# A change to a kernel

A Trainium2 kernel in raw Bass. Each change is traced through the code before it is run; then its result is given, and at the end why.

## The inputs

From the reference program:

~~~python
D_MODEL = 1024
BATCH = 1
SEQ = 512
DEPTH = 1
DEC_BATCH = 1
DEC_SEQ = 64
PAST_LEN = 512
CHUNK = 64
MIX_WIDTH = D_MODEL
R_WIDTH = MIX_WIDTH // 2
R_HEAD = 64
R_HEADS = R_WIDTH // R_HEAD
DECAY_LORA = 64
AAA_LORA = 64
GATE_LORA = 128
R_PROJ = 3 * R_WIDTH + DECAY_LORA + AAA_LORA + GATE_LORA
R_GN_EPS = R_HEAD * 1e-5
M_WIDTH = MIX_WIDTH - R_WIDTH
M_HEADDIM = 64
M_HEADS = M_WIDTH // M_HEADDIM
M_GROUPS = 2
M_STATE = 64
CONV_W = 4
CONV_DIM = M_WIDTH + 2 * M_GROUPS * M_STATE
M_PROJ = M_WIDTH + CONV_DIM + M_HEADS
IN_PROJ = R_PROJ + M_PROJ
N_KEYS = 128
N_EXPERTS = N_KEYS * N_KEYS
P_HEADS = 8
P_QDIM = 256
P_TOPK = 16
PEER_BLOCK = 256
NORM_EPS = 1e-6
kernel_name = 'hymba_rwkv7_mamba2_peer_stream_step'
~~~

The reference program's inputs, by name, type and shape:

~~~text
x_prompt: float32 [1, 512, 1024]
x_sample: float32 [1, 64, 1024]
state_rwkv_shift: float32 [1, 1, 1792]
state_rwkv_wkv: float32 [1, 1, 8, 64, 64]
state_mamba_conv: float32 [1, 1, 3, 768]
state_mamba_ssm: float32 [1, 1, 8, 64, 64]
norm1_w: float32 [1, 1024]
w_in: float32 [1, 1024, 3080]
rwkv_mu: float32 [1, 1792]
rwkv_w0: float32 [1, 512]
rwkv_w2: float32 [1, 64, 512]
rwkv_a0: float32 [1, 512]
rwkv_a2: float32 [1, 64, 512]
rwkv_g2: float32 [1, 128, 512]
rwkv_k_k: float32 [1, 512]
rwkv_k_a: float32 [1, 512]
rwkv_r_k: float32 [1, 8, 64]
rwkv_ln_w: float32 [1, 512]
rwkv_ln_b: float32 [1, 512]
mamba_conv_w: float32 [1, 4, 768]
mamba_conv_b: float32 [1, 768]
mamba_dt_bias: float32 [1, 8]
mamba_A_log: float32 [1, 8]
mamba_D: float32 [1, 8]
mamba_norm_w: float32 [1, 512]
w_out: float32 [1, 1024, 1024]
norm2_w: float32 [1, 1024]
peer_w_q: float32 [1, 1024, 2048]
peer_sub_keys: float32 [1, 2, 128, 128]
peer_u: float32 [1, 16384, 1024]
peer_v: float32 [1, 16384, 1024]
final_norm_w: float32 [1024]
~~~

## The kernel

This version passes the check below. Parts that the changes do not touch are left out, as marked.

~~~python
from collections import namedtuple
from contextlib import ExitStack
import numpy as np
import concourse.bass as bass
from concourse import mybir
F32 = mybir.dt.float32
F32R = mybir.dt.float32r
U32 = mybir.dt.uint32
ALU = mybir.AluOpType
ACT = mybir.ActivationFunctionType
AX_X = mybir.AxisListType.X
P = 128
D_MODEL = 1024
SEQ = 512
DEC_SEQ = 64
TOK = SEQ + DEC_SEQ
HALF = TOK // 2
DT = D_MODEL // P
R_WIDTH = 512
M_WIDTH = 512
HEADS = 8
HD = 64
# ... lines 23 to 29 left out
N_KEYS = 128
# ... lines 31 to 42 left out
LEVELS = 6
HALF_T = 64
JJ = 4
NG = N_KEYS // JJ
# ... lines 47 to 59 left out
def shape_constants():
# ... lines 61 to 74 left out
    for n in range(LEVELS):
        b = 1 << n
        low = (s // (2 * b) == t // (2 * b)) & (s // b > t // b)
        c[:, C_LEV + HALF_T * n:C_LEV + HALF_T * (n + 1)] = (low | (s == t)) if n else low
        if n == 0:
            high = (s // 2 == t // 2) & (t > s)
# ... lines 81 to 86 left out
def three_products(pe, out, ah, al, bh, bl, first, last):
    pe.matmul(out, ah, bh, start=first, stop=False)
    pe.matmul(out, ah, bl, start=False, stop=False)
    return pe.matmul(out, al, bh, start=False, stop=last)
class Acts:
    def __init__(self, core, ctx, name, x=None):
        self.x = core.sb(name + "_x", [P, DT, TOK], ctx=ctx) if x is None else x
        self.hi = core.sb(name + "_hi", [P, DT, TOK], F32R, ctx=ctx)
        self.lo = core.sb(name + "_lo", [P, DT, TOK], F32R, ctx=ctx)
class Core:
    def __init__(self, nc, ctx, a):
        self.nc, self.ctx, self.a = nc, ctx, a
# ... lines 99 to 103 left out
        self.x_in = [self.sem(f"x_in{n}") for n in range(4)]
        self.norm_sems = [self.sem("norm_" + n) for n in
                          ("squared", "summed", "added", "rooted", "scaled", "high", "low")]
        self.wout_loaded = [self.sem(f"wout_loaded{n}") for n in range(4)]
        self.wout_high, self.wout_low = self.sem("wout_high"), self.sem("wout_low")
        self.o_high, self.o_low = self.sem("o_high"), self.sem("o_low")
        self.chains = {name: Chain(self.sem(name + "_chain")) for name in ("pe", "act", "pool", "dve")}
    def sb(self, name, shape, dt=F32, ctx=None):
        return (ctx or self.ctx).enter_context(self.nc.sbuf_tensor(name, shape, dt))
# ... lines 113 to 117 left out
    def bank(self, n):
        return self.psum[:, n % 8, :]
# ... lines 120 to 129 left out
class Gemm:
    def __init__(self, core, ctx, name, acts, count, dram, banks=(0, 1, 2, 3)):
        self.ring = len(banks) // 2
        self.acts = acts
        self.core, self.count, self.dram, self.banks = core, count, dram, banks
        self.raw = core.sb(name + "_raw", [P, 3, DT * P], ctx=ctx)
        self.wh = core.sb(name + "_wh", [P, self.ring, DT * P], F32R, ctx=ctx)
        self.wl = core.sb(name + "_wl", [P, self.ring, DT * P], F32R, ctx=ctx)
        self.loaded = [core.sem(f"{name}_loaded{n}") for n in range(3)]
        self.high = core.sem(name + "_high")
        self.low = core.sem(name + "_low")
        self.done = core.sem(name + "_done")
        self.taken = core.sem(name + "_taken")
    def load(self, sp, c):
        if c >= 3:
            sp.wait_ge(self.low, c - 2)
        sp.dma_start(self.raw[:, c % 3, :], self.dram[c]).then_inc(self.loaded[c % 3], 16)
    def split_high(self, act, c):
        act.wait_ge(self.loaded[c % 3], 16 * (c // 3 + 1))
        if c >= self.ring:
            act.wait_ge(self.done, c - self.ring + 1)
        act.activation(self.wh[:, c % self.ring, :], self.raw[:, c % 3, :], ACT.Copy).then_inc(self.high, 1)
    def split_low(self, eng, c):
        eng.wait_ge(self.high, c + 1)
        eng.tensor_tensor(self.wl[:, c % self.ring, :], self.raw[:, c % 3, :],
                           self.wh[:, c % self.ring, :].bitcast(F32), ALU.subtract).then_inc(self.low, 1)
    def multiply(self, pe, c):
        self.can_multiply(pe, c)
        for half in range(2):
            for dt in range(DT):
                ins = self.product(pe, c, half, dt)
        ins.then_inc(self.done, 1)
    def multiply_half(self, pe, c, half, norm=None):
        if half == 0:
            self.can_multiply(pe, c)
        for dt in range(DT):
            if norm:
                pe.wait_ge(norm.low, norm.b16 + half * DT + dt + 1)
            ins = self.product(pe, c, half, dt)
        if half:
            ins.then_inc(self.done, 1)
    def can_multiply(self, pe, c):
        pe.wait_ge(self.low, c + 1)
        if c >= self.ring:
            pe.wait_ge(self.taken, c - self.ring + 1)
    def product(self, pe, c, half, dt):
        cols, w = slice(half * HALF, (half + 1) * HALF), slice(dt * P, (dt + 1) * P)
# ... lines 177 to 180 left out
class HalfNorm:
    def __init__(self, core, ctx, name, acts, which, bank):
        self.core, self.acts, self.which, self.b = core, acts, which, bank
# ... lines 184 to 187 left out
        self.squared, self.summed, _, self.rooted, self.scaled, self.high, self.low = core.norm_sems
        self.b16, self.b18, self.b2 = which * 2 * DT, which * 2 * (DT + 1), which * 2
    def x(self, half, dt):
        return self.acts.x[:, dt, half * HALF:(half + 1) * HALF]
    def act_square(self, act, half, dt):
        n = half * DT + dt
        if n >= 4:
            act.wait_ge(self.summed, self.b16 + n - 3)
        act.activation(self.sq[:, n % 4], self.x(half, dt), ACT.Square).then_inc(self.squared, 1)
    def pe_sum(self, pe, half, dt):
        n = half * DT + dt
        pe.wait_ge(self.squared, self.b16 + n + 1)
# ... lines 200 to 205 left out
    def act_high(self, act, half, dt):
        act.wait_ge(self.scaled, self.b18 + half * (DT + 1) + dt + 2)
        act.activation(self.acts.hi[:, dt, half * HALF:(half + 1) * HALF], self.y[:, (half * DT + dt) % 4],
                       ACT.Copy).then_inc(self.high, 1)
# ... lines 210 to 213 left out
    def dve_scale(self, dve, half, dt):
        n = half * DT + dt
        if n >= 4:
            dve.wait_ge(self.low, self.b16 + n - 3)
# ... lines 218 to 220 left out
    def dve_low(self, dve, half, dt):
        n, cols = half * DT + dt, slice(half * HALF, (half + 1) * HALF)
        dve.wait_ge(self.high, self.b16 + n + 1)
        dve.tensor_tensor(self.acts.lo[:, dt, cols], self.y[:, n % 4], self.acts.hi[:, dt, cols].bitcast(F32),
                          ALU.subtract).then_inc(self.low, 1)
# ... lines 226 to 229 left out
                self.dve_scale(dve, half, dt)
            if dt:
                self.dve_low(dve, half, dt - 1)
class AddNorm(HalfNorm):
# ... lines 234 to 239 stand in the diff
        if dt >= 3:
# ... lines 241 to 247 stand in the diff
            dve.wait_ge(self.added, half * (DT - 2) + dt - 1)
        dve.tensor_tensor(self.slot(half, 0), self.slot(half, 0), self.slot(half, dt), ALU.add).then_inc(self.added, 1)
    def pe_sums(self, pe, half):
        o = self.core.psum[:, self.b + half, 0:HALF]
        pe.wait_ge(self.added, (half + 1) * (DT - 2))
        pe.matmul(o, self.core.ones[:, :], self.slot(half, 0), start=True, stop=False)
        pe.wait_ge(self.squared, self.b16 + (half + 1) * DT)
        pe.matmul(o, self.core.ones[:, :], self.slot(half, DT - 1), start=False, stop=True).then_inc(self.summed, 1)
    def act_root(self, act, half):
# ... lines 257 to 262 stand in the diff
        self.rows = core.sb("param_rows", [P, 8, R_WIDTH], ctx=ctx)
        self.heads_row = core.sb("mamba_D", [P, HEADS], ctx=ctx)
        self.wout = core.same_place("wout_hi_b", [P, DT * P])
        self.w2_g2 = core.sb("w2_g2", [P, 2, R_WIDTH], ctx=ctx)
        self.w2, self.g2 = self.w2_g2[:, 0, :], self.w2_g2[:, 1, :]
        self.loaded = core.sem("mix_params_in")
    def load(self, sp, a):
        for dst, src in ((self.cst[:, :], a["consts"]), (self.rows[:, :, :], a["rows"]),
                         (self.heads_row[:, :], a["mamba_D"]), (self.w2[:, :], a["w2"]), (self.g2[:, :], a["g2"])):
            sp.dma_start(dst, src).then_inc(self.loaded, 16)
class TileRows:
# ... lines 274 to 281 left out
    def load_pm(self, sp, a, i, part):
        tok, T, rc, xc = TILES[i]
        sp.dma_start(self.pm[:, i % 2, part, 0:T], a["pm"][:, part, rc:rc + T]).then_inc(self.pm_in[i % 2], 16)
# ... lines 285 to 291 left out
def project_in(core, following, tiles):
    nc, a = core.nc, core.a
    with ExitStack() as ctx:
        acts = Acts(core, ctx, "in")
        norm = HalfNorm(core, ctx, "n1", acts, 0, 4)
# ... lines 297 to 323 left out
        with nc.Block() as block:
            @block.sync
            def _(sp):
                for n in range(4):
                    sp.dma_start(acts.x[:, 2 * n:2 * n + 2, :], a["x"][:, 2 * n:2 * n + 2]).then_inc(core.x_in[n], 16)
# ... lines 329 to 373 left out
            def _(pool):
# ... lines 375 to 378 left out
                pool.wait_ge(norm.low, norm.b16 + DT)
# ... lines 380 to 382 left out
            def _(pe):
# ... lines 384 to 387 left out
                for dt in range(DT):
                    pe.wait_ge(norm.low, norm.b16 + dt + 1)
# ... lines 390 to 398 left out
            def _(act):
# ... lines 400 to 402 left out
                for dt in range(DT):
                    act.wait_ge(core.x_in[dt // 2], 16)
# ... lines 405 to 426 left out
                for c in range(-1, NCT - 1):
                    act.wait_ge(gemm.done, c + 2)
# ... lines 429 to 459 left out
                    else:
# ... lines 461 to 464 left out
                        act.activation(out[:, c % 3, HALF:TOK], a1, ACT.Silu).then_inc(gemm.taken, 1)
# ... lines 466 to 468 left out
            def _(dve):
# ... lines 470 to 472 left out
                for dt in range(DT):
                    norm.dve_scale(dve, 0, dt)
                    if dt == DT - 2:
                        dve.wait_ge(gemm.low, 1)
# ... lines 477 to 483 left out
                for c in range(RT):
# ... lines 485 to 495 left out
                    dve.scalar_tensor_tensor(out=out[:, c % 3, 0:RWIN], in0=tmp[:, 0, 0:RWIN], scalar=mu[:, c:c + 1],
                                             in1=row[:, 1:], op0=ALU.mult, op1=ALU.add).then_inc(mixed, 1)
                    dve.wait_ge(mixed, c + 1)
                for x in range(XT_):
# ... lines 500 to 510 left out
                    dve.scalar_tensor_tensor(out=tmp[:, 1, :], in0=row[:, 3:3 + XWIN], scalar=cw[:, x, 3:4],
                                             in1=tmp[:, 0, :], op0=ALU.mult, op1=ALU.add).then_inc(conved, 1)
# ... lines 513 to 515 left out
def tile_parts():
    parts = [(name, 0) for name in ("A1", "A2", "A2b", "A3", "A4", "A5")]
    between = {1: ("C1", "Y1", "S1", "A1"), 2: ("C2", "A2", "Y2", "A2b", "S2"), 3: ("C3", "A3", "Y3", "S3"),
               4: ("A4", "C4"), 5: ("A5",)}
    for i in range(NT):
        parts.append(("B1", i))
        for n in range(1, last_level(i) + 1):
            parts.append((f"L{n}", i))
            for name in between.get(n, ()):
                j = i + {"A": 1, "Y": 0, "S": 0, "C": -1}[name[0]]
                if 0 <= j < NT:
                    parts.append((name, j))
        parts.append(("B5", i))
    return parts + [(f"C{n}", NT - 1) for n in range(1, 5)]
def last_level(i):
# ... lines 531 to 537 stand in the diff
    for part, i in tile_parts():
        one = {
            "A1": [("k", "act"), ("w", "dve"), ("a", "dve"), ("r", "act"), ("v", "act"), ("g", "act"),
                   ("mb", "act"), ("mx", "act"), ("mz", "act")],
# ... lines 542 to 547 left out
            "S2": [("rb0", "dve"), ("rb1", "dve")],
            "S3": [("rk0", "act"), ("rk1", "act")],
            "B5": [("y", "act"), ("om", "act"), ("u", "act"), ("o", "act"), ("s", "dve")],
            "C4": [("or", "act")],
# ... lines 552 to 558 stand in the diff
            n = int(part[1])
            one = [(f"q{n}{e}", "dve" if n < LEVELS else "act") for e in range(2)] + pieces[:1]
            one += [(f"x{n}{e}", "act") for e in range(2)] + pieces[1:]
            one += {1: [("yo0", "dve"), ("yo1", "dve")], 2: [("yd", "dve")], 3: [("st", "dve")]}.get(n, [])
        jobs += [(name, NT - 1 if name.startswith("wo") else i, taker) for name, taker in one]
    return jobs
class Banks:
    def __init__(self, core, jobs):
        self.core = core
        self.done = core.sem("banks_done")
        self.taken = {"act": core.sem("banks_taken_act"), "dve": core.sem("banks_taken_dve")}
        self.number, self.order, count = {}, [], {"act": 0, "dve": 0}
        for n, (name, i, taker) in enumerate(jobs):
# ... lines 572 to 574 left out
    def start(self, pe, name, i):
# ... lines 576 to 578 left out
        return self.core.bank(n)
    def finish(self, ins):
        ins.then_inc(self.done, 1)
    def get(self, eng, name, i):
        n = self.number[name, i]
        eng.wait_ge(self.done, n + 1)
        return self.core.bank(n)
    def took(self, ins, name, i):
# ... lines 587 to 593 stand in the diff
            return core.sb(name, list(shape), dt, ctx)
        cst, rows, heads_row, w2, g2 = params.cst, params.rows, params.heads_row, params.w2, params.g2
        wout_lo_a = core.same_place("wout_lo_a", [P, DT * P])
        kr = sb("k_r_tok", P, 2, HEADS, HD)
# ... lines 598 to 677 left out
            names = " ".join("abc"[0:len(ap.shape) - 1])
            return ap.rearrange(f"p {names} -> p ({names})")
        o_lo = rows_of_tile.o_lo
        w_raw = [flat(pm_in[:, :, :, :])[:, DT * HALF:DT * HALF + DT * P], flat(dab[:, :, :])]
# ... lines 682 to 687 stand in the diff
            if c == 0:
                a_over(act, LAST)
            if c == 1:
                job_done(act, "g", LAST)
            if c == 2:
                job_done(act, "yd", LAST)
            if c == 3:
                job_done(act, "st", LAST)
            if c >= 4:
                job_done(act, f"wo{2 * (c - 4) + 1}", LAST)
            act.wait_ge(core.wout_loaded[c % 2], 16 * (c // 2 + 1))
            act.activation(w_hi[c % 4], w_raw[c % 2], ACT.Copy).then_inc(core.wout_high, 1)
        def out_split_low(dve, c):
            dve.wait_ge(core.wout_high, c + 1)
            dve.tensor_tensor(w_lo[c % 4], w_raw[c % 2], w_hi[c % 4].bitcast(F32), ALU.subtract).then_inc(core.wout_low, 1)
        def out_piece(pe, p):
            c, part = p // 2, p % 2
            if p < 2:
                pe.wait_ge(core.o_low, 4 * (p + 1))
            if part == 0:
                pe.wait_ge(core.wout_low, c + 1)
            o = b.start(pe, f"wo{p}", LAST)[:, 0:HALF]
            for dt in range(4 * part, 4 * part + 4):
                w = slice(dt * P, (dt + 1) * P)
                ins = three_products(pe, o, w_hi[c % 4][:, w], w_lo[c % 4][:, w], o_hi[:, dt], o_lo[:, dt],
                                     dt == 4 * part, dt == 4 * part + 3)
            b.finish(ins)
        def out_add(dve, p):
            c, part = p // 2, p % 2
            x = om[:, c, 0:HALF]
            if part:
                b.wait_taken(dve, f"wo{p - 1}", LAST)
            else:
                dve.wait_ge(core.x_in[c // 2], 32)
            o = b.get(dve, f"wo{p}", LAST)[:, 0:HALF]
            b.took(dve.tensor_tensor(x, o, x, ALU.add), f"wo{p}", LAST)
        def b_over(eng, i):
            b.wait_taken(eng, "s", i)
            b.wait_taken(eng, "om", i)
# ... lines 727 to 757 left out
        with nc.Block() as block:
            @block.sync
            def _(sp):
                def load(i):
                    for n in range(2):
                        rows_of_tile.load_pm(sp, a, i, slice(n * RT // 2, (n + 1) * RT // 2))
                    rows_of_tile.load_xbc_dt(sp, a, i)
                    rows_of_tile.load_z(sp, a, i)
                def out_load(c):
                    sp.dma_start(w_raw[c % 2], a["w_out"][c]).then_inc(core.wout_loaded[c % 2], 16)
                def out_loads(sp):
                    b.wait_taken(sp, "mz", LAST - 1)
                    out_load(0)
                    job_done(sp, "cst1", LAST)
                    out_load(1)
                    for n in range(4):
                        sp.wait_ge(core.o_low, 2 * n + 2)
                        sp.dma_start(om[:, 2 * n:2 * n + 2, 0:HALF], a["x"][:, 2 * n:2 * n + 2, 0:HALF]).then_inc(
                            core.x_in[n], 16)
# ... lines 777 to 782 stand in the diff
                sp.dma_start(ht[:, 3, :, :], a["ssm_in"]).then_inc(sample_in, 16)
                for i, (tok, T, rc, xc) in enumerate(TILES):
                    if i == LAST - 1:
                        out_loads(sp)
                    b_over(sp, i)
                    if i + 2 < NT:
                        load(i + 2)
# ... lines 790 to 795 left out
            def _(pe):
# ... lines 797 to 888 left out
                def b1(i, tok, T, rc, xc):
# ... lines 890 to 899 left out
                    if T == P:
                        lo, hi = slice(0, HALF_T), slice(HALF_T, P)
# ... lines 902 to 958 left out
                def join(i, tok, T, rc, xc):
                    lo, hi = slice(0, HALF_T), slice(HALF_T, P)
# ... lines 961 to 972 left out
                def b5(i, tok, T, rc, xc):
# ... lines 974 to 976 left out
                    cols = [slice(h * HD, (h + 1) * HD) for h in range(HEADS)]
# ... lines 978 to 981 left out
                    def pick(o, lhs, rhs, h, first, last):
                        return pe.matmul(o[0:T, cols[h]], lhs[0:T, h % 2, h // 2, 0:T], rhs[0:T, h, :],
                                         start=first, stop=last, skip_group_check=True)
                    def to_state(o, lhs, rhs, first):
                        for h in range(HEADS):
                            q, e = h // 2, h % 2
                            ins = pe.matmul(o[e * HD:(e + 1) * HD, q * HD:(q + 1) * HD], lhs[0:T, cols[h]],
# ... lines 989 to 993 left out
                    o = b.start(pe, "y", i)
                    for q in range(4):
                        pair_state(o, aT, q, q == 0)
# ... lines 997 to 1002 stand in the diff
                    u = b.start(pe, "u", i)
                    o = b.start(pe, "o", i)
                    for q in range(4):
# ... lines 1006 to 1010 left out
                    b.wait_taken(pe, "y", i)
                    for e in range(2):
                        b.wait_taken(pe, f"x{last}{e}", i)
# ... lines 1014 to 1020 stand in the diff
                        b.wait_taken(pe, f"rb{e}", i)
                    for h in range(HEADS):
                        ins = pick(o, rb, us, h, False, True)
# ... lines 1024 to 1031 left out
                def c1(i, tok, T, rc, xc):
                    for p in out_pieces("C1", i):
                        out_piece(pe, p)
# ... lines 1035 to 1042 left out
            def _(act):
# ... lines 1044 to 1084 left out
                def b1(i, tok, T, rc, xc):
# ... lines 1086 to 1091 left out
                    if i == LAST:
                        a_over(act, LAST)
                        b.wait_taken(act, "or", 2)
                        b.wait_taken(act, "om", 2)
                        for dt in range(DT):
                            act.activation(o_hi[:, dt], om[:, dt, 0:HALF], ACT.Copy).then_inc(core.o_high, 1)
# ... lines 1098 to 1109 left out
                def join(i, tok, T, rc, xc):
                    lo, hi = slice(0, HALF_T), slice(HALF_T, P)
# ... lines 1112 to 1205 left out
            def _(dve):
# ... lines 1207 to 1232 left out
                def a2(i, tok, T, rc, xc):
                    dve.wait_ge(ksq, i + 1)
                    dve.tensor_reduce(small[0:T, 0, :], t0[0:T], AX_X, ALU.add).then_inc(knorm_in, 1)
# ... lines 1236 to 1239 left out
                    STT(out=km[0:T], in0=t0[0:T], scalar=1.0, in1=kt[0:T], op0=ALU.add, op1=ALU.mult).then_inc(kmod, 1)
# ... lines 1241 to 1253 left out
                def a4(i, tok, T, rc, xc):
# ... lines 1255 to 1262 left out
                    dve.tensor_reduce(bonus2[0:T, i % 2, :], t1[0:T], AX_X, ALU.add).then_inc(bonus_sum, 1)
# ... lines 1264 to 1279 left out
                def b1(i, tok, T, rc, xc):
# ... lines 1281 to 1287 left out
                    for e in range(2):
# ... lines 1289 to 1294 left out
                        TT(x, x, bc(cst[0:T, C_IDB:C_IDB + HALF_T], 1, [T, 12, HALF_T]), ALU.add).then_inc(first_rdy, 1)
# ... lines 1296 to 1303 left out
                def level(n):
                    def run(i, tok, T, rc, xc):
                        for e in range(2):
                            in_blocks(f"q{n}{e}", i, T, pq[0:T, e], C_LEV + n * HALF_T)
                        if i == LAST and n == 1:
                            b.wait_taken(dve, "mz", LAST)
# ... lines 1310 to 1318 left out
                        if n == 4:
# ... lines 1320 to 1322 left out
                            TS(msmall[0:T, 2, 0:2], msmall[0:T, 1, 0:2], 1.0 / 256, NORM_EPS, ALU.mult,
                               ALU.add).then_inc(mnorm_in, 1)
# ... lines 1325 to 1355 left out
                def c1(i, tok, T, rc, xc):
# ... lines 1357 to 1363 left out
                    link(dve.tensor_reduce(small_b[0:T, 2, :], t1[0:T], AX_X, ALU.add))
                    TS(small_b[0:T, 4, :], small_b[0:T, 2, :], 1.0 / HD, GN_EPS, ALU.mult, ALU.add).then_inc(gnorm_in, 1)
                def c3(i, tok, T, rc, xc):
                    dve.wait_ge(gnorm, i + 1)
                    dve.reciprocal(small_b[0:T, 6, :], small_b[0:T, 5, :]).then_inc(ginv, 1)
                    if i == NT - 1:
                        scale_outputs(dve, link, i, T)
                        for p in out_pieces("C1", i):
                            out_add(dve, p)
                def c4(i, tok, T, rc, xc):
                    for p in out_pieces("C4", i):
                        out_add(dve, p)
                run_parts({"A1": a1, "A2": a2, "A2b": a2b, "A3": a3, "A4": a4, "A5": a5, "Y1": y1, "Y2": y2, "Y3": y3, "B1": b1, "S1": s1, "S2": s2, "B5": b5, "C1": c1, "C3": c3, "C4": c4,
                           **{f"L{n}": level(n) for n in range(1, LEVELS)}})
# ... lines 1378 to 1395 stand in the diff
        def load(sp, c):
            if c >= 4:
                sp.wait_ge(w_low, DT + c - 3)
            sp.dma_start(raw(c), a["w_out"][c]).then_inc(loaded[c % 4], 16)
        def split_high(act, c):
            act.wait_ge(loaded[c % 4], 16 * (c // 4 + 1 + (4 if c % 4 < 2 else 0)))
            act.activation(wh(c), raw(c), ACT.Copy).then_inc(w_high, 1)
        def split_low(eng, c):
# ... lines 1404 to 1485 stand in the diff
def route_jobs(nq):
    jobs, h = [], 0
    for c in range(nq):
# ... lines 1489 to 1493 left out
def route(core, norm, gemm, jobs, sel, numbers, keys, gelu, gelu_sent, sel_out):
    nc, a = core.nc, core.a
    with ExitStack() as ctx:
        def sb(name, *shape, dt=F32):
            return core.sb(name, list(shape), dt, ctx)
        NC = 2 * P_HEADS
        job_of_q = {n: j for j, (kind, n) in enumerate(jobs) if kind == "q"}
# ... lines 1501 to 1524 left out
        LAST = len(jobs) - 1
# ... lines 1526 to 1554 left out
        def pe_route(pe, spread):
            def scores(c):
# ... lines 1557 to 1559 left out
                for n, (tok, T, _, _) in enumerate(TILES):
                    bank = core.bank(4 + 2 * (c % 2) + n // 4)
# ... lines 1562 to 1575 left out
            for dt in range(DT):
                pe.wait_ge(norm.low, norm.b16 + dt + 1)
# ... lines 1578 to 1591 left out
        def act_route(act, spread):
            def take_scores(c):
# ... lines 1594 to 1597 left out
                bank = core.bank(4 + 2 * (c % 2))
                act.activation(sc[:, c % 2, 0:4, :], bank.rearrange("p (n k) -> p n k", n=4), ACT.Copy)
                bank = core.bank(5 + 2 * (c % 2))
                act.activation(sc[0:DEC_SEQ, c % 2, 4, :], bank[0:DEC_SEQ, 0:P], ACT.Copy).then_inc(s_taken, 1)
# ... lines 1602 to 1613 left out
            for j, (kind, n) in enumerate(jobs):
# ... lines 1615 to 1620 left out
                act.wait_ge(gemm.done, j + 1)
# ... lines 1622 to 1635 left out
        def dve_route(dve, spread):
# ... lines 1637 to 1655 left out
            def finish_picks(h):
                hs = slice(h * TOPK, (h + 1) * TOPK)
                for side in range(2):
                    dve.wait_ge(keyed, 2 * h + side + 1)
                    e4 = match[:, side].rearrange("p n (a b) -> p n a b", a=TOPK)
                    dve.tensor_reduce(picks[:, :, side, hs], e4, AX_X, ALU.add).then_inc(picked, 1)
# ... lines 1662 to 1696 left out
class U:
    def __init__(self, core, ctx):
        self.dram = core.a["u"]
        self.raw = core.sb("u_raw", [P, 2, 2, DT * P], ctx=ctx)
        self.hi = core.sb("u_high", [P, 2, DT * P], F32R, ctx=ctx)
        self.lo = core.sb("u_low", [P, 2, DT * P], F32R, ctx=ctx)
        self.loaded = [core.sem(f"u_in{n}") for n in range(2)]
        self.high, self.low = core.sem("u_high_done"), core.sem("u_low_done")
    def load(self, sp, g, s):
        sp.dma_start(self.raw[:, s], self.dram[bass.ds(g * JJ + 2 * s, 2)].rearrange(
            "c p n -> p c n")).then_inc(self.loaded[s], 16)
    def split_high(self, act, g, jj):
        act.wait_ge(self.loaded[jj // 2], g * 16 + 16)
        act.activation(self.hi[:, jj % 2], self.raw[:, jj // 2, jj % 2], ACT.Copy).then_inc(self.high, 1)
    def split_low(self, pool, g, jj):
        pool.wait_ge(self.high, g * JJ + jj + 1)
        pool.tensor_tensor(self.lo[:, jj % 2], self.raw[:, jj // 2, jj % 2], self.hi[:, jj % 2].bitcast(F32),
                           ALU.subtract).then_inc(self.low, 1)
def spread_gates(core, acts, u, sel, iota, gelu, gelu_sent_ahead, sel_out, gemm):
    nc, a = core.nc, core.a
    with ExitStack() as ctx:
        FOUR, SLOTS, PER = 4, 4, 2 * TB // 4
# ... lines 1719 to 1721 left out
        pair = core.sb("onehot_pairs", [P, SLOTS, 2 * FOUR, N_KEYS], ctx=ctx)
# ... lines 1723 to 1780 left out
        def low(pool, it, s):
# ... lines 1782 to 1793 left out
        def pe_spread(pe):
            pe.sem_inc(hid_done, 4)
            pe.wait_ge(sel_out, NT)
            with pe.Fori(0, steps) as it:
                for g in range(PER):
# ... lines 1799 to 1802 left out
                    cols = slice(half * HALF, (half + 1) * HALF)
# ... lines 1804 to 1916 left out
def experts(core, acts, u, project, route, spread):
    nc, a = core.nc, core.a
    with ExitStack() as ctx:
        def sb(name, *shape, dt=F32):
            return core.sb(name, list(shape), dt, ctx)
        OUTS = 2 * DT
        QW = D_MODEL // 4
        wh, wl = sb("w_high", P, 2, JJ, TOK, dt=F32R), sb("w_low", P, 2, JJ, TOK, dt=F32R)
# ... lines 1925 to 1937 left out
        w_low = core.sem("w_low_done")
# ... lines 1939 to 1941 left out
        def groups(whole, loaded, before=None, after=None, align=None):
# ... lines 1943 to 1997 left out
        def hidden(pe, g):
            for jj in range(JJ):
# ... lines 2000 to 2002 left out
                for half in range(2):
                    o = core.psum[:, 2 * (jj % 2) + half, 0:HALF]
                    cols = slice(half * HALF, (half + 1) * HALF)
# ... lines 2006 to 2010 left out
        def out(pe, g, par):
            for k in range(OUTS):
# ... lines 2013 to 2017 left out
                for jj in range(JJ):
                    if k == 0:
                        pe.wait_ge(w_low, g * JJ + jj + 1 + 2)
                    w = slice(jj * QW + dt % 2 * P, jj * QW + dt % 2 * P + P)
                    cols = slice(half * HALF, (half + 1) * HALF)
# ... lines 2023 to 2031 left out
        def gated_high(act, g, par, jj):
# ... lines 2033 to 2035 left out
            act.activation(wh[:, par, jj, :], prod[:, jj % 2, :], ACT.Copy).then_inc(w_high, 1)
# ... lines 2037 to 2061 left out
        def gate(dve, g, par, jj, made):
# ... lines 2063 to 2065 left out
            dve.wait_ge(w_low, g * JJ + jj + 1)
            dve.tensor_tensor(prod[:, jj % 2, :], gelu[:, jj % 2, :], gates[:, par, :, jj],
                              ALU.mult).then_inc(prod_done, 1)
        def gated_low(dve, g, par, jj):
            dve.wait_ge(w_high, g * JJ + jj + 1)
            dve.tensor_tensor(wl[:, par, jj, :], prod[:, jj % 2, :], wh[:, par, jj, :].bitcast(F32),
                              ALU.subtract).then_inc(w_low, 1)
# ... lines 2073 to 2086 left out
        def add_out(dve, g, q):
            for k in range(4 * q, 4 * q + 4):
                x = acts.x[:, k // 2, (k % 2) * HALF:(k % 2 + 1) * HALF]
                dve.wait_ge(out_done, g * OUTS + k + 1 + O2)
                dve.tensor_tensor(x, core.psum[:, 4 + k % 4, 0:HALF], x, ALU.add).then_inc(out_added, 1)
        LAST = NG - 1
# ... lines 2093 to 2097 left out
        squared, SQ0 = [norm_squared, core.sem("last_squared1")], [4 * DT, 0]
# ... lines 2099 to 2104 left out
        def out_last(pe):
            for k in range(OUTS):
                half, dt = k // DT, k % DT
                if half == 0 and dt % 2 == 0:
                    pe.wait_ge(v_low, LAST * 4 + dt // 2 + 1)
                pe.wait_ge(out_added, LAST * OUTS + k + 1)
                o = core.psum[:, 4 + k % 4, 0:HALF]
                for jj in range(JJ):
                    if k == 0:
                        pe.wait_ge(w_low, LAST * JJ + jj + 1 + 2)
                    w = slice(jj * QW + dt % 2 * P, jj * QW + dt % 2 * P + P)
                    cols = slice(half * HALF, (half + 1) * HALF)
# ... lines 2117 to 2122 left out
        def sum_squares(pe, half):
# ... lines 2124 to 2126 left out
            pe.wait_ge(squared[half], SQ0[half] + DT)
            pe.matmul(o, core.ones[:, :], square_of(half, DT - 1), start=False, stop=True).then_inc(summed, 1)
        def add_last(dve, k):
            half, dt = k // DT, k % DT
            x = acts.x[:, dt, half * HALF:(half + 1) * HALF]
            dve.wait_ge(out_done, LAST * OUTS + k + 1 + O2)
            dve.tensor_tensor(x, core.psum[:, 4 + k % 4, 0:HALF], x, ALU.add).then_inc(out_added, 1)
        def add_squares(dve, half, dt):
            dve.wait_ge(squared[half], SQ0[half] + dt + 1)
            if dt >= 2:
                dve.wait_ge(sq_added[half], dt - 1)
            dve.tensor_tensor(squares[half][0], squares[half][0], square_of(half, dt), ALU.add).then_inc(sq_added[half], 1)
# ... lines 2139 to 2141 left out
        def scale(dve, half, dt):
            cols = slice(half * HALF, (half + 1) * HALF)
# ... lines 2144 to 2154 left out
        def act_after(act):
            for dt in range(DT):
                act.wait_ge(out_added, 4 + LAST * OUTS + dt + 1)
                if dt >= 3:
                    act.wait_ge(sq_added[0], dt - 2)
                act.activation(square_of(0, dt), acts.x[:, dt, 0:HALF], ACT.Square).then_inc(squared[0], 1)
            for dt in range(DT - 1):
                act.wait_ge(out_added, 4 + LAST * OUTS + DT + dt + 1)
                if dt >= 3:
                    act.wait_ge(sq_added[1], dt - 2)
                act.activation(square_of(1, dt), acts.x[:, dt, HALF:], ACT.Square).then_inc(squared[1], 1)
# ... lines 2166 to 2179 left out
        def dve_before(dve):
# ... lines 2181 to 2184 left out
            dve.sem_inc(w_low, 2)
            dve.sem_inc(out_added, 4)
        def dve_after(dve):
# ... lines 2188 to 2191 left out
            for dt in range(DT):
# ... lines 2193 to 2195 left out
                if dt == DT - 1:
                    dve.wait_ge(out_added, 4 + LAST * OUTS + 2 * DT)
                    dve.wait_ge(squared[1], DT - 1)
                    x = acts.x[:, dt, HALF:]
                    dve.tensor_tensor(square_of(1, dt), x, x, ALU.mult).then_inc(squared[1], 1)
# ... lines 2201 to 2207 left out
        def sp_after(sp):
            stores = [(0, 0, 2), (0, 2, 4), (0, 4, 6), (0, 6, 8), (1, 0, 2), (1, 2, 4), (1, 4, 6), (1, 6, 7), (1, 7, 8)]
            for half, d0, d1 in stores:
                cols = slice(half * HALF, (half + 1) * HALF)
                sp.wait_ge(scaled, SCALE0 + half * DT + d1)
                sp.dma_start(a["y"][:, d0:d1, cols], y[:, d0:d1, cols]).then_inc(stored, 16)
            sp.wait_ge(stored, 16 * len(stores))
        with nc.Block() as block:
# ... lines 2216 to 2219 left out
            def _(pool):
# ... lines 2221 to 2223 left out
                for jj in range(2, JJ):
                    u.split_low(pool, 0, jj)
                with pool.Fori(0, NH - 1) as it:
                    for jj in range(JJ):
                        u.split_low(pool, it + 1, jj)
# ... lines 2229 to 2235 left out
            @block.vector
            def _(dve):
                groups(dve_whole, dve_loaded, dve_before, dve_after)(dve)
def build(nc, a):
# ... lines 2240 to 2250 stand in the diff
            sel = core.sb("picks_by_token", [P, 3, TOK], ctx=inner)
            numbers = core.sb("numbers", [P, N_KEYS], ctx=inner)
            gelu = core.sb("gelu_ahead", [P, 2, TOK], ctx=inner)
            gelu_sent = [core.sem(f"gelu_ahead_sent{n}") for n in range(2)]
            sel_out = core.sem("picks_out")
            with ExitStack() as both:
                jobs = route_jobs(2 * P_HEADS)
                tiles = [a["w_q"][n] if kind == "q" else a["u"][KEY4 + n] for kind, n in jobs]
                norm = AddNorm(core, both, "n2", acts, 1, 4)
                keys = core.sb("sub_keysT", [P, 2, N_KEYS], ctx=both)
                gemm = Gemm(core, both, "q", acts, len(jobs), tiles)
                project = project_out(core, acts, norm, gemm, u)
                routing = route(core, norm, gemm, jobs, sel, numbers, keys, gelu, gelu_sent, sel_out)
            spread = spread_gates(core, acts, u, sel, numbers, gelu, gelu_sent, sel_out, gemm)
# ... lines 2265 to 2273 left out
def lay_out(inp):
# ... lines 2275 to 2282 left out
    def rows(x):
# ... lines 2284 to 2332 left out
    return tuple(np.ascontiguousarray(o) for o in outs)
~~~

## The check

Each version is built for the chip and then run in the instruction-level simulator with its race detector on. The run must end, and the outputs must be finite and agree with the reference within bounds. A version can fail by a data race, a semaphore race, a deadlock, NaN or inf, wrong values, a read of memory that it has not written, or a refusal by the build. The simulator fills memory that was never written with NaN and refuses most reads of bytes that still belong to an earlier tile.

## Change 1, to the kernel above

~~~diff
--- before.py
+++ after.py
@@ -234,6 +234,7 @@
     def __init__(self, core, ctx, name, acts, which, bank):
         HalfNorm.__init__(self, core, ctx, name, acts, which, bank)
         self.added = core.norm_sems[2]
+        self.rows = [tuple(range(DT)), OUT_ORDER]
     def slot(self, half, dt):
         return self.sq[:, half if dt == 0 else 2 + dt % 2]
     def act_square(self, act, half, dt):
@@ -241,7 +242,7 @@
             act.wait_ge(self.added, half * (DT - 2) + dt - 2)
         elif half and dt:
             act.wait_ge(self.summed, self.b16 + 1)
-        act.activation(self.slot(half, dt), self.x(half, dt), ACT.Square).then_inc(self.squared, 1)
+        act.activation(self.slot(half, dt), self.x(half, self.rows[half][dt]), ACT.Square).then_inc(self.squared, 1)
     def dve_add(self, dve, half, dt):
         dve.wait_ge(self.squared, self.b16 + half * DT + dt + 1)
         if dt >= 2:
@@ -257,6 +258,7 @@
         act.wait_ge(self.summed, self.b16 + half + 1)
         act.activation(self.root[:, half], self.core.psum[:, self.b + half, 0:HALF], ACT.Sqrt,
                        bias=self.core.eps[:, 0:1], scale=1.0 / D_MODEL).then_inc(self.rooted, 1)
+OUT_ORDER = (DT - 2, DT - 1, *range(DT - 2))
 class MixParams:
     def __init__(self, core, ctx):
         self.cst = core.sb("shape_constants", [P, C_N], ctx=ctx)
@@ -531,7 +533,7 @@
     return LEVELS if TILES[i][1] == P else LEVELS - 1
 def out_pieces(part, i):
     if i == NT - 1:
-        return {"L2": (0, 1), "L3": (2, 3), "L4": (4, 5), "L5": (7, 8), "B5": (9,), "C1": tuple(range(10, 16))}.get(part, ())
+        return {"L2": (0, 1), "L3": (2, 3), "L4": (4, 5), "L5": (7, 8), "B5": (9, 10), "C1": tuple(range(11, 16))}.get(part, ())
     return (6,) if (part, i) == ("C4", NT - 2) else ()
 def mixer_jobs():
     jobs = []
@@ -552,7 +554,8 @@
         }.get(part, [])
         pieces = [(f"wo{p}", "dve") for p in out_pieces(part, i)]
         if part == "B5":
-            one[3:3] = pieces
+            one[3:3] = pieces[1:]
+            one[1:1] = pieces[:1]
         elif part[0] == "C":
             one = pieces + one
         if part[0] == "L":
@@ -587,7 +590,7 @@
         ins.then_inc(self.order[self.number[name, i]][0], 1)
     def wait_taken(self, eng, name, i):
         eng.wait_ge(*self.order[self.number[name, i]])
-def mix(core, params, rows_of_tile, om):
+def mix(core, params, rows_of_tile, om, raw_ahead):
     nc, a = core.nc, core.a
     with ExitStack() as ctx:
         def sb(name, *shape, dt=F32):
@@ -682,6 +685,7 @@
         w_hi = [wout_hi_a[:, :], params.wout[:, :], wout_hi_lo_c[:, 0], wout_hi_d[:, :]]
         w_lo = [wout_lo_a[:, :], wout_lo_b[:, :], wout_hi_lo_c[:, 1], wout_lo_d[:, :]]
         LAST = NT - 1
+        core.wout_kept = [(w_hi[n], w_lo[n]) for n in (2, 3)]
         def job_done(eng, name, i):
             eng.wait_ge(b.done, b.number[name, i] + 1)
         def out_split_high(act, c):
@@ -777,6 +781,10 @@
                     for c in range(2, DT):
                         sp.wait_ge(core.wout_low, c - 1)
                         out_load(c)
+                    sp.wait_ge(core.wout_low, DT)
+                    job_done(sp, "wo9", LAST)
+                    for c in range(3):
+                        sp.dma_start(raw_ahead[:, c + 1], a["w_out"][c]).then_inc(core.wout_loaded[c], 16)
                 rows_of_tile.load_z(sp, a, 0)
                 load(1)
                 sp.dma_start(st[:, 3, :, :], a["wkv_in"]).then_inc(sample_in, 16)
@@ -997,6 +1005,8 @@
                     for h in range(HEADS):
                         ins = pick(o, ak, vt, h, False, True)
                     b.finish(ins)
+                    for p in out_pieces("B5", i)[:1]:
+                        out_piece(pe, p)
                     pe.wait_ge(om_rdy, i + 1)
                     outs("om", i, T, ym)
                     pe.wait_ge(rk_rdy, 2 * (i + 1))
@@ -1014,7 +1024,7 @@
                     for h in range(HEADS):
                         ins = pick(u, xt, ys, h, True, True)
                     b.finish(ins)
-                    for p in out_pieces("B5", i):
+                    for p in out_pieces("B5", i)[1:]:
                         out_piece(pe, p)
                     b.wait_taken(pe, "u", i)
                     for e in range(2):
@@ -1378,18 +1388,23 @@
 def project_out(core, acts, norm, following, u):
     nc, a = core.nc, core.a
     with ExitStack() as ctx:
-        KEPT = DT - 2
-        more_h = core.sb("wout_wh", [P, KEPT, DT * P], F32R, ctx=ctx)
-        more_l = core.sb("wout_wl", [P, KEPT, DT * P], F32R, ctx=ctx)
+        AGAIN = DT - 2
+        more_h = core.sb("wout_wh", [P, AGAIN - 2, DT * P], F32R, ctx=ctx)
+        more_l = core.sb("wout_wl", [P, AGAIN - 2, DT * P], F32R, ctx=ctx)
         om = acts.x
         loaded, w_high, w_low, high, low = core.wout_loaded, core.wout_high, core.wout_low, core.o_high, core.o_low
         done, added = core.sem("wout_done"), core.sem("wout_added")
         cols = slice(HALF, TOK)
         def raw(c):
-            return u.raw[:, c % 4 // 2, c % 2]
+            place = (c + 1) % 4
+            return u.raw[:, place // 2, place % 2]
         def wh(c):
+            if c >= AGAIN:
+                return core.wout_kept[c - AGAIN][0]
             return u.hi[:, c] if c < 2 else more_h[:, c - 2]
         def wl(c):
+            if c >= AGAIN:
+                return core.wout_kept[c - AGAIN][1]
             return u.lo[:, c] if c < 2 else more_l[:, c - 2]
         def bank(k):
             return core.psum[:, (2, 3, 6, 7)[k % 4], 0:HALF]
@@ -1404,82 +1419,76 @@
             eng.wait_ge(w_high, DT + c + 1)
             eng.tensor_tensor(wl(c), raw(c), wh(c).bitcast(F32), ALU.subtract).then_inc(w_low, 1)
         def sp_out(sp):
-            for c in range(4):
-                load(sp, c)
+            load(sp, 3)
             for n in range(4):
+                pair = slice(OUT_ORDER[2 * n], OUT_ORDER[2 * n] + 2)
                 sp.wait_ge(low, DT + 2 * n + 2)
-                sp.dma_start(acts.x[:, 2 * n:2 * n + 2, cols], a["x"][:, 2 * n:2 * n + 2, cols]).then_inc(core.x_in[n], 16)
-            for c in range(4, DT):
+                sp.dma_start(acts.x[:, pair, cols], a["x"][:, pair, cols]).then_inc(core.x_in[OUT_ORDER[2 * n] // 2], 16)
+            for c in range(4, AGAIN):
                 load(sp, c)
             for c in range(3):
                 following.load(sp, c)
-            sp.wait_ge(w_low, 2 * DT)
+            sp.wait_ge(w_low, DT + AGAIN)
         def pool_out(pool):
-            pool.wait_ge(w_low, DT + 2)
-            for c in range(2, DT):
+            for c in range(AGAIN):
                 split_low(pool, c)
             for c in range(2):
                 following.split_low(pool, c)
             pool.wait_ge(done, DT)
         def pe_out(pe):
-            for c in range(DT):
-                pe.wait_ge(w_low, DT + c + 1)
-                if c >= 4:
-                    pe.wait_ge(added, c - 3)
-                for dt in range(DT):
-                    if c == 0:
-                        pe.wait_ge(low, DT + dt + 1)
+            for k, c in enumerate(OUT_ORDER):
+                if c < AGAIN:
+                    pe.wait_ge(w_low, DT + c + 1)
+                if k >= 4:
+                    pe.wait_ge(added, k - 3)
+                for n, dt in enumerate(OUT_ORDER):
+                    if k == 0:
+                        pe.wait_ge(low, DT + n + 1)
                     w = slice(dt * P, (dt + 1) * P)
-                    ins = three_products(pe, bank(c), wh(c)[:, w], wl(c)[:, w], acts.hi[:, dt, cols],
-                                         acts.lo[:, dt, cols], dt == 0, dt == DT - 1)
+                    ins = three_products(pe, bank(k), wh(c)[:, w], wl(c)[:, w], acts.hi[:, dt, cols],
+                                         acts.lo[:, dt, cols], n == 0, n == DT - 1)
                 ins.then_inc(done, 1)
-                if c == 1:
+                if k == 2:
                     norm.pe_sums(pe, 0)
         def act_out(act):
-            for dt in range(DT):
-                if dt == 6:
-                    split_high(act, 0)
+            for dt in OUT_ORDER:
                 act.activation(acts.hi[:, dt, cols], om[:, dt, cols], ACT.Copy).then_inc(high, 1)
-            split_high(act, 1)
-            split_high(act, 2)
+            for c in range(3):
+                split_high(act, c)
             for dt in range(DT):
                 norm.act_square(act, 0, dt)
-            for c in range(3, DT):
+            for c in range(3, AGAIN):
                 split_high(act, c)
             following.split_high(act, 0)
-            for c in range(DT):
-                act.wait_ge(added, c + 1)
-                norm.act_square(act, 1, c)
-                if c == 1:
+            for k in range(DT):
+                act.wait_ge(added, k + 1)
+                norm.act_square(act, 1, k)
+                if k == 2:
                     norm.act_root(act, 0)
-                if c == 2:
                     following.split_high(act, 1)
-                if 3 <= c < 7:
-                    for dt in range(2 * c - 6, 2 * c - 4):
+                if 3 <= k < 7:
+                    for dt in range(2 * k - 6, 2 * k - 4):
                         norm.act_high(act, 0, dt)
         def dve_out(dve):
-            for dt in range(DT):
-                if dt == 6:
-                    split_low(dve, 0)
-                dve.wait_ge(high, DT + dt + 1)
+            for n, dt in enumerate(OUT_ORDER):
+                dve.wait_ge(high, DT + n + 1)
                 dve.tensor_tensor(acts.lo[:, dt, cols], om[:, dt, cols], acts.hi[:, dt, cols].bitcast(F32),
                                   ALU.subtract).then_inc(low, 1)
-            split_low(dve, 1)
             for dt in range(1, DT - 1):
                 norm.dve_add(dve, 0, dt)
-            for c in range(DT):
+            for k, c in enumerate(OUT_ORDER):
                 x = acts.x[:, c, cols]
                 dve.wait_ge(core.x_in[c // 2], 48)
-                dve.wait_ge(done, c + 1)
-                dve.tensor_tensor(x, bank(c), x, ALU.add).then_inc(added, 1)
-                if c >= 2:
-                    norm.dve_add(dve, 1, c - 1)
-                if c == 2:
+                dve.wait_ge(done, k + 1)
+                dve.tensor_tensor(x, bank(k), x, ALU.add).then_inc(added, 1)
+                if k >= 2:
+                    norm.dve_add(dve, 1, k - 1)
+                if k == 2:
                     norm.dve_invert(dve, 0)
-                if 3 <= c < 7:
-                    for dt in range(2 * c - 6, 2 * c - 4):
+                if 3 <= k < 7:
+                    for dt in range(2 * k - 6, 2 * k - 4):
                         norm.dve_scale(dve, 0, dt)
-                    for dt in range(2 * c - 6, 2 * c - 4):
+                    for dt in range(2 * k - 6, 2 * k - 4):
                         norm.dve_low(dve, 0, dt)
     return ProjectOut(sp_out, pool_out, pe_out, act_out, dve_out)
 ProjectOut = namedtuple("ProjectOut", "sp pool pe act dve")
@@ -2240,11 +2249,14 @@
     with ExitStack() as ctx:
         core = Core(nc, ctx, a)
         x = core.sb("res_x", [P, DT, TOK])
+        with ExitStack() as place:
+            core.sb("below_raw", [P, 2, DT, TOK], ctx=place)
+            raw_ahead = core.sb("wout_raw_ahead", [P, 4, DT * P], ctx=place)
         with ExitStack() as both:
             params = MixParams(core, both)
             rows_of_tile = TileRows(core, both)
             project_in(core, params, rows_of_tile)
-            mix(core, params, rows_of_tile, x)
+            mix(core, params, rows_of_tile, x, raw_ahead)
         acts = Acts(core, ctx, "res", x)
         u = U(core, ctx)
         with ExitStack() as inner:
~~~

### Trace

1. The hunks in order.
 - AddNorm gains `self.rows = [tuple(range(DT)), OUT_ORDER]`; `act_square` reads `self.x(half, self.rows[half][dt])`.
 - `OUT_ORDER = (DT - 2, DT - 1, *range(DT - 2))` = (6,7,0,1,2,3,4,5), at module level.
 - `out_pieces`: piece 10 moves from C1 to B5. `mixer_jobs` puts piece 9 at index 1 of B5 and piece 10 at index 3 of the old list.
 - `mix` takes `raw_ahead`, sets `core.wout_kept`, and `out_loads` adds three loads into `raw_ahead[:, 1..3]` on `wout_loaded[0..2]`.
 - PE `b5` issues piece 9 after "y" and piece 10 after "u".
 - `project_out` keeps chunks 6 and 7 split from `mix`, shrinks `more_h`/`more_l`, rotates `raw`, and reorders every engine.
 - `build` makes a scoped placeholder `raw_ahead`.

2. Name lookup. `OUT_ORDER` stands after the class, but it is read only in `__init__` and in functions run from `build`, after the module has loaded. A generator or `*range` at module level is legal. This closes.

3. Job order. Old B5 list: y, om, u, o, s. `one[3:3] = [wo10]` gives y, om, u, wo10, o, s; then `one[1:1] = [wo9]` gives y, wo9, om, u, wo10, o, s. PE code for i = LAST: `o = b.start(pe, "y", i)`, finish, `out_piece(9)`, om, then `u = b.start(pe, "u", i)`, `o = b.start(pe, "o", i)`, u finished, piece 10, then o finished. Before the change the list was y, om, u, wo9, o, s, with the same "o" started before the piece. `finish` counts `done` in instruction order: y, wo9, om, u, wo10, o matches the list. For other i, `out_pieces("B5", i)` is empty. Bank choice is by job number, so "o" sits one bank after wo10 and start order differs from job order only as before. This closes.

4. Does PE deadlock on piece 9 or 10? Piece 9 is c = 4, part 1. `pe.wait_ge(core.wout_low, c + 1)` occurs only for part 0, so piece 8 in L5 has met wout_low 5. Piece 10 is c = 5, part 0: it needs wout_low 6. `out_split_high(5)` on ACT waits for `wo{2*(c-4)+1}` = wo3 done, and `wout_loaded[1]` 48; the load of chunk 5 needs wout_low 4. Where ACT and DVE call split 5 is left out. If ACT issued split 5 after taking "o" there would be a cycle, but splits needing only wo3 were tied to earlier levels; the printed lines do not place them. Chunk 6 of w_hi slot 2 needs wo5 done, chunk 7 needs wo7 done, so ACT can do all by L5. The calls are not changed by the diff.

5. Takers' order. "y" is taken by ACT, wo9 by DVE, om by ACT, u by ACT, wo10 by DVE, o by ACT, s by DVE. DVE order in `taken` counts must follow job order: wo9, wo10, s against what DVE runs. DVE's B5 code is left out; DVE adds pieces through `out_pieces(part, i)` in C1 (`c3`) and C4, both printed. For B5, `b5` on DVE presumably loops `out_pieces("B5", i)` and then takes s. With (9, 10) it adds 9 then 10; the list has both before s, so counts agree if that loop precedes the s take, as one-piece order required before (wo9 before s). In C1 the list puts pieces first: 11..15.
 `out_add(10)` is part 0: it waits `x_in[2]` ≥ 32. That load is issued after o_low 6, long before. `out_add(11)` waits wo10 taken. This closes on the printed lines.

6. Does PE wait for a bank that DVE frees only later? Banks are job number mod 8. Inserted wo9 shifts om and u by one place. The job 8 earlier than y, wo9, om, u, wo10, o, s lies in L5's list: q5 pair, wo7, x5 pair, wo8 and so on, all with takers running before B5. For piece 10: eight back from wo10 is within q5/x5/A5/L5 work. "o" eight earlier: list back is wo10, u, om, wo9, y, then wo8, x51, x50. `T` is 64 for LAST, so last_level is 5 and A5 does not exist for j = NT. `b.start("o")` before u finishes needs x50 taken, and s needs wo8 or thereabouts. None depends on u. Closed.

7. The ends of `out_loads`. SP waits `wout_low` 8, then `job_done(sp, "wo9", LAST)`, then loads into `raw_ahead`. SP program order: `if i == LAST - 1: out_loads(sp)` and after that `b_over(sp, LAST-1)`, with `load(i + 2)` only for i + 2 < NT. For i = LAST−1 = 3, i + 2 = 5 = NT, so nothing is loaded after; the SP stall cannot starve a tile. Later SP lines are left out (790–795), probably final state stores, which can wait.

8. Who lives in the bytes of `raw_ahead`? The placeholder is at res_x end + 2·DT·TOK·4 = 36,864 bytes, which is the size of acts.hi and lo (each 8·576·4 = 18,432). So it begins where `u.raw` will begin: `U` follows `Acts(core, ctx, "res", x)`, and `u_raw` is [P,2,2,1024], 16,384 bytes, the same as `raw_ahead`. `u.raw[:, place//2, place%2]` at place 1..3 is `raw_ahead[:, 1..3]`. `raw(c)`: c = 0→1, 1→2, 2→3, 3→0. Matches.
 Within `mix`, the same bytes belong to rows_of_tile. Bytes from 36,864 + 4,096 (place 1) to 36,864 + 16,384 past res_x. params: cst, rows 8·512·4 = 16,384, heads_row, w2_g2 4,096, then TileRows (pm, xbc...). What occupies 40,960–53,248 depends on omitted declarations. The waits chosen, wout_low 8 and wo9 done, point at `w_raw`/w_hi of chunk 4 (slot 0) and pm. wo9 is the last reader of chunk 4's w_hi[0], w_lo[0]; wout_low 8 ends reads of w_raw. Whether the overlap is with pm_in (w_raw[0] begins at DT·HALF floats = 9,216 bytes of pm), o_lo or others is open here.

9. Could o_lo lie there? `rows_of_tile.o_lo` is read by pieces up to 15, after wo9. `w_raw[0]` is at `flat(pm_in)[:, DT*HALF:DT*HALF + DT*P]`, with the first DT·HALF floats evidently o_lo. cst length C_N: 64·LEVELS plus others; rows 16,384; w2_g2 4,096; so params end near 26 KB and pm begins there. pm is [P,2,RT,128]-like: R_PROJ = 1792, RT = 14, so 2·14·128·4 = 14,336 bytes if T slots are 128 wide. If pm starts at about 26 KB, o_lo spans 26–36 KB and w_raw[0] about 36–40 KB, with the rest of pm to about 41 KB. Place 1 begins at 40,960, beyond o_lo by this estimate. The layout also skips place 0, at 36,864, consistent with avoiding something there (w_raw[0] tail or another). The exact owners rest on left-out lines; nothing printed shows a conflict.

10. `wout_loaded` counts. In mix, chunks 0..7 use `[c % 2]`: each of 0 and 1 reaches 64. Ahead loads: [0] 80, [1] 80, [2] 16. `split_high` waits 16·(c//4 + 1 + 4 if c%4 < 2): c=0 → 80, c=1 → 80, c=2 → 16, c=3 → 16, c=4 → 96, c=5 → 96. Load 3 gives [3] 16; load 4 and 5 give 96. All prior increments on [0] were waited by ACT before wout_low 8. Closed.
 load(4) waits `w_low` ≥ DT + 1: chunk 0 subtracted, raw place 1 free. load(5): DT + 2, place 2. Matches.

11. `w_high`, `w_low` counts: ACT splits 0,1,2 then 3,4,5; the Pool loop splits low 0..5 alone. w_low ends at 14 = DT + AGAIN, which SP awaits. Formerly DVE did 0 and 1; Pool's old opening wait was for that. One incrementer now, so values are unambiguous. Pool `tensor_tensor` subtract in SBUF is legal, fp32 inputs as `following.split_low(pool, c)` uses.
 ACT writing `u.hi[:,0]` in project_out touches bytes of mix tensors, but the mix Block has ended; `project_out` runs in a later block.

12. Kept pairs: `core.wout_kept` = slots 2 and 3, holding chunks 6 and 7 (6%4 = 2, 7%4 = 3). `wh(6)` = kept[0]. Their memory, `wout_hi_lo_c`, `wout_hi_d`, `wout_lo_d`, must survive into project_out beside acts.hi/lo, u.raw, u.hi/lo, sel, gemm and more_*. The declarations are left out (598–677). The change to the later blocks therefore relies on a placement the printed lines do not show. `more_h` and `more_l` each lose two chunks, so 2·2·4,096 = 16,384 bytes are released; space does not grow.

13. PE in `pe_out` skips `w_low` for chunks 6 and 7. Their last writes were waited in mix by pieces 12 and 14 (`pe.wait_ge(core.wout_low, c + 1)`, c = 6, 7), on the same engine, so the bytes are ready.

14. Does the reordered norm deadlock? PE k = 0, 1 use kept chunks; k = 2 is c = 0 and needs w_low 9; then `norm.pe_sums(pe, 0)`. ACT at k = 1 runs `act_square(1, 1)`, which waits `summed`, that is pe_sums after k = 2. PE up to k = 2 needs no `added` from `core.sem("wout_added")`; it needs the half-0 squares and adds, which ACT and DVE issue before their k loops. DVE at k = 2 adds (added 3), then `dve_add(1, 1)` waits the square of ACT k = 1, then `dve_invert` waits `act_root`, issued by ACT after square k = 2 (added 3 is met). ACT k = 3 needs added 4, and DVE reaches it after the invert. PE k = 4 waits added 1, k = 7 waits added 4. Splits 3..5 stand before ACT's k loop and need SP, Pool and, through SP's waits on `low`, DVE. No cycle.

15. Data order in `project_out`. `x_in` index is OUT_ORDER[2n]//2 = 3,0,1,2; each reaches 48. The x reload waits low DT + 2n + 2, which in OUT_ORDER covers both the high and low reads of that pair. `pe.wait_ge(low, DT + n + 1)` matches DVE's order. Banks (2,3,6,7) avoid norm banks 4 and 5, and bank reuse at k ≥ 4 waits the right add. `rows[1][k]` squares x row OUT_ORDER[k], just added as k. Sums are order-free.

16. Weighing. Counts, job order and the rotated raw places agree. Remaining risks are placement of the kept slots, owners under `raw_ahead`, and the position of split 5 relative to piece 10. The riskiest new access is the ahead load into mix-time bytes, guarded by `sp.wait_ge(core.wout_low, DT)` and `job_done(sp, "wo9", LAST)`. No printed line breaks it, so a pass is forecast, with a data race as the likeliest failure.

Verdict before the run: it passes the check (chance of passing: 70 in 100).

### Result

The version read memory that it had not written, or went out of bounds.

~~~text
RuntimeError: Attempt to read data for sbuf tensor u_raw (id: 98) accessed memory that's potentially conflicting with
  - wout_raw_ahead (line 112, 
~~~

## Trying a fix

The message says that a read named through `u_raw` (id 98) met bytes that still belong to `wout_raw_ahead`; it is cut after "line 112,". Step 8 shows why they coincide: `below_raw` spans 2·8·576·4 = 36,864 bytes, as do `acts.hi` and `acts.lo`, so `raw_ahead` and `u.raw` share bytes. The added loads in `out_loads` write chunks 0 to 2 as `raw_ahead[:, 1..3]`. The next block's `split_high` reads them through `raw(c)`, which names `u.raw`. Nothing writes them through `u.raw` in between, so waits of 80, 80 and 16 on `wout_loaded` cannot help. The changed `raw` sets this off. A repair must read each chunk through the tensor that wrote it. Chunks 3 to 5 are loaded through `u.raw` and stay. `raw` serves both splits, so one place suffices; `core.wout_kept` already names its writers' tensors.

~~~diff
--- before.py
+++ after.py
@@ -687,4 +687,5 @@
         LAST = NT - 1
         core.wout_kept = [(w_hi[n], w_lo[n]) for n in (2, 3)]
+        core.wout_ahead = [raw_ahead[:, n + 1] for n in range(3)]
         def job_done(eng, name, i):
             eng.wait_ge(b.done, b.number[name, i] + 1)
@@ -1397,4 +1398,6 @@
         cols = slice(HALF, TOK)
         def raw(c):
+            if c < 3:
+                return core.wout_ahead[c]
             place = (c + 1) % 4
             return u.raw[:, place // 2, place % 2]
~~~

Both splits of chunks 0, 1 and 2 now read under the name that wrote them, with the same bytes, shape and waits. Loads 4 and 5 overwrite places 1 and 2 through `u.raw` only after `w_low` 9 and 10, and are read back through `u.raw`. No count or allocation changes. What may still show is a fault behind the first: the placement of the kept slots beside later tensors, or a race over mix-time bytes, both resting on left-out lines. Chance of passing: 85 in 100.

The patched version passed the check.

The try blamed "the changed `raw`", but `raw` named `u.raw` before the change too; what set the refusal off is that the loads of chunks 0 to 2 moved to `raw_ahead`. The run confirms that the refusal came from the name of the read; the patched version was not run on a chip. Bytes, waits and the early loads stay as the change had them, so the patch only satisfies the check while the program does the same, and gives up nothing. `build`, which owns `raw_ahead`, could instead pass it to `project_out`. Neither hunk was tested alone, and no other part of the change is proven singly.

## Why change 1 failed

The deciding rule is in the text of the check: most reads of bytes that still belong to an earlier tile are refused. Before the change `sp_out` loaded chunks 0 to 3 itself through `u.raw`, so every split read what that name had written.

By the printed sizes the data is already right and `split_high` waits on `wout_loaded`, so only the checker objects to this read; a chip was not run. Which tensors of `mix` hold those bytes before the early loads stands in left-out lines, so for those loads' waits the patched version's pass speaks.

The trace in hindsight. Step 8 is right about the bytes and places but stopped short. It found that the bytes are shared and closed with "Matches". It assumed that equal addresses suffice and did not ask through which tensor they were written, although the check's own text refuses most reads of bytes held by another tile.

Step 10 then proved the semaphore counts for chunks 0 to 2 and did not ask which tensor `raw(c)` names. Step 16 ranked a data race as the likeliest failure; no run showed one. Its "No printed line breaks it" is false: the early load into `raw_ahead` and the `raw` that returns `u.raw` are both printed. Step 4's reserve about split 5 and step 12's about the kept slots named no fault, and the patched version keeps both arrangements. Step 6 has a slip that the run did not turn on: by the printed lists, the jobs eight before `y` and `wo9` are `wo6` and `or` of C4, not jobs of L5.

To carry over. When a change loads data early through a placeholder tensor laid over a later one, check that each read uses the tensor that was written, until the later tensor is itself written there: the simulator refuses most reads of the same bytes under another name, even where address and semaphore agree.
